# A change to a kernel

A Trainium2 kernel in raw Bass. Each change is traced through the code before it is run; then its result is given, and at the end why.

## The inputs

From the reference program:

~~~python
D_MODEL = 4096
BATCH = 1
SEQ = 256
DEPTH = 1
D_SSM = D_MODEL // 2
SSM_GROUP = 16
N_GROUPS = D_SSM // SSM_GROUP
STATE = 64
DT_MIN = 1e-3
DT_MAX = 1e-1
HEAD_DIM = 128
D_ATTN = D_MODEL // 2
N_HEADS = D_ATTN // (2 * HEAD_DIM)
Q_BLOCK = 128
SUBLN_EPS = 1e-5
N_BUCKETS = 32
MAX_DISTANCE = 128
EPS = 1e-6
N_IN = 2 * D_SSM + 4 * D_ATTN + 2 * D_MODEL
NEG_INF = -1e30
kernel_name = 'hybrid_s5_diffattn_adaln_block'
_drawn_inputs = setup_inputs
def setup_inputs(seed: int = 0) -> dict:
    key = jax.random.key(seed)
    ks = jax.random.split(key, 32)
    f32 = jnp.float32
    def nrm(k, shape, scale):
        return jax.random.normal(k, shape, f32) * scale
    L = DEPTH
    lam_re = -0.5 + nrm(ks[6], (L, N_GROUPS, STATE), 0.01)
    lam_im = (math.pi * jnp.arange(STATE, dtype=f32))[None, None, :] + nrm(ks[7], (L, N_GROUPS, STATE), 0.01)
    log_dt = jax.random.uniform(ks[8], (L, N_GROUPS), f32, math.log(DT_MIN), math.log(DT_MAX))
    return {
        'x': nrm(ks[0], (BATCH, SEQ, D_MODEL), 1.0),
        'c': nrm(ks[1], (BATCH, D_MODEL), 1.0),
        'norm_g': 1.0 + nrm(ks[2], (L, D_MODEL), 0.02),
        'w_ada': nrm(ks[3], (L, D_MODEL, 3 * D_MODEL), 0.5 * D_MODEL ** -0.5),
        'b_ada': nrm(ks[4], (L, 3 * D_MODEL), 0.02),
        'w_in': nrm(ks[5], (L, D_MODEL, N_IN), D_MODEL ** -0.5),
        'ssm_lambda_re': lam_re,
        'ssm_lambda_im': lam_im,
        'ssm_log_dt': log_dt,
        'ssm_b_re': nrm(ks[9], (L, N_GROUPS, STATE, SSM_GROUP), (0.5 / SSM_GROUP) ** 0.5),
        'ssm_b_im': nrm(ks[10], (L, N_GROUPS, STATE, SSM_GROUP), (0.5 / SSM_GROUP) ** 0.5),
        'ssm_c_re': nrm(ks[11], (L, N_GROUPS, SSM_GROUP, STATE), (0.5 / STATE) ** 0.5),
        'ssm_c_im': nrm(ks[12], (L, N_GROUPS, SSM_GROUP, STATE), (0.5 / STATE) ** 0.5),
        'ssm_d': nrm(ks[13], (L, N_GROUPS, SSM_GROUP), 1.0),
        'w_glu': nrm(ks[14], (L, D_SSM, D_SSM), D_SSM ** -0.5),
        'lambda_q1': nrm(ks[15], (L, HEAD_DIM), 0.1),
        'lambda_k1': nrm(ks[16], (L, HEAD_DIM), 0.1),
        'lambda_q2': nrm(ks[17], (L, HEAD_DIM), 0.1),
        'lambda_k2': nrm(ks[18], (L, HEAD_DIM), 0.1),
        'subln_g': 1.0 + nrm(ks[19], (L, 2 * HEAD_DIM), 0.02),
        'w_out_ssm': nrm(ks[20], (L, D_SSM, D_MODEL), D_SSM ** -0.5),
        'w_out_attn': nrm(ks[21], (L, D_ATTN, D_MODEL), D_ATTN ** -0.5),
        'w_o': nrm(ks[22], (L, D_MODEL, D_MODEL), D_MODEL ** -0.5),
        'rel_bias': nrm(ks[23], (N_BUCKETS, N_HEADS), 0.5),
        'final_g': 1.0 + nrm(ks[24], (D_MODEL,), 0.02),
    }
def setup_inputs(seed=0):
    import zlib
    import numpy as np
    out = dict(_drawn_inputs(seed))
    spreads = {}
    factors = {'norm_g': 8.0,
     'b_ada': 6.498,
     'ssm_lambda_re': 64.0,
     'ssm_lambda_im': 64.0,
     'ssm_log_dt': 64.0,
     'ssm_b_re': 64.0,
     'ssm_b_im': 64.0,
     'ssm_c_re': 64.0,
     'ssm_c_im': 64.0,
     'w_glu': 3.971,
     'lambda_q1': 8.0,
     'lambda_k1': 8.0,
     'lambda_q2': 64.0,
     'lambda_k2': 58.596,
     'subln_g': 27.837,
     'final_g': 8.23}
    for name, (base, spread) in spreads.items():
        noise = np.random.default_rng([zlib.crc32(name.encode()), seed]).standard_normal(out[name].shape)
        drawn = base * np.exp(spread * noise) if base else spread * noise
        out[name] = __import__('jax').numpy.asarray(drawn.astype(out[name].dtype))
    for name, factor in factors.items():
        out[name] = (out[name] * factor).astype(out[name].dtype)
    return out
~~~

## The kernel

This version passes the check below. Parts that the changes do not touch are left out, as marked.

~~~python
from contextlib import ExitStack
import math
import concourse.bass as bass
from concourse import mybir
F32 = mybir.dt.float32
F32R = mybir.dt.float32r
ALU = mybir.AluOpType
ACT = mybir.ActivationFunctionType
AX = mybir.AxisListType
P = 128
TOK = 256
NH = TOK // P
D = 4096
KT = D // P
CB = 512
UT = 4
UPB = KT // UT
RING = 4
# ... lines 19 to 21 left out
BLK_A, BLK_B, BLK_C = 4, 20, 16
SHIFT_SCALE = 2 * D
ADA_CB = 1024
ADA_UNITS = D // (2 * P)
NADA = SHIFT_SCALE // ADA_CB
R0 = NADA * ADA_UNITS
# ... lines 28 to 35 stand in the diff
W_F = W_E + 8 * UPB
ADA_C = (D // ADA_CB) * ADA_UNITS
ROUND = 1.5 * 2.0 ** 23
# ... lines 39 to 47 left out
def build(nc, x, c_col, g_col, w_ada, bada_col, bada_gate, w_in, lam_re, lam_im, log_dt,
# ... lines 49 to 51 left out
    with ctx:
        def sb(name, shape, dt=F32):
            return ctx.enter_context(nc.sbuf_tensor(name, shape, dt))
        def sem(name):
            return ctx.enter_context(nc.semaphore(name))
        raw = sb("raw", [P, RING, UT, CB])
        w_hi = sb("w_hi", [P, 2, UT, CB], F32R)
        w_lo = sb("w_lo", [P, 2, UT, CB], F32R)
# ... lines 60 to 62 left out
        stage = sb("stage", [P, 2, NH, CB])
        work = sb("work", [P, 9216])
        ident = sb("ident", [P, P])
# ... lines 66 to 75 left out
        bank = [ctx.enter_context(nc.psum_tensor(f"bank{i}", [P, CB], F32)) for i in range(8)]
        def carve(base, off, shape):
            n = 1
            for s in shape:
                n *= s
            ap = base[:, off:off + n]
            if len(shape) == 1:
                return ap
            names = "abcd"[:len(shape)]
            return ap.rearrange(f"p ({' '.join(names)}) -> p {' '.join(names)}",
                                **{k: v for k, v in zip(names, shape)})
        def wk(off, *shape):
            return carve(work, off, shape)
        featf = feat[:, :, :].rearrange("p k t -> p (k t)")
        xs = carve(featf, 0, (NH, D))
        bb = wk(0, 2, 16, ST)
        adacc = wk(2048, 2, ADA_CB)
        hf = wk(4096, 2, UT, TOK)
        coef_l = wk(6144, 2, 16, ST)
        b_ld = carve(stage[:, :, :, :].rearrange("p b h c -> p (b h c)"), 0, (2, 16, ST))
        npar = wk(8192, 1024)
        PH, LO, FR = wk(2048, 2, TOK), wk(2560, 2, TOK), wk(3072, 2, TOK)
        FA = wk(3584, TOK)
        T1, T2, HH = wk(5632, 2, TOK), wk(6144, 2, TOK), wk(6656, 2, TOK)
        bd = wk(7168, 2, 2, 2, ST)
# ... lines 101 to 107 stand in the diff
        q_in, k_in, v_in, za_in, bias_in = (wk(1024 + 512 * i, NH, TOK) for i in range(5))
        qT, kT = wk(3584, 2, TOK), wk(4096, 2, TOK)
        sc = wk(4608, 2, 2, TOK)
        at = wk(5632, 2, TOK)
        aT = wk(6144, 2, TOK)
        ya = wk(6656, 2, TOK)
        szA = wk(7168, 2, TOK)
        subg = wk(7680, TOK)
        grow = wk(7936, ADA_CB)
        ysT = wk(0, 16, TOK)
        zs, sz, sig, ys = (wk(4096 + 1024 * i, NH, CB) for i in range(4))
        ga, gs, part, mrg = (wk(4096 + 1024 * i, NH, CB) for i in range(4))
        obuf = carve(featf, 0, (NH, D))
        xb = wk(0, 2, NH, CB)
        gate_b = wk(2048, 2, CB)
        fg = wk(3072, D)
        junk = wk(7168, NH, CB)
        proj_d = nc.dram_tensor("proj_scratch", (TOK, NIN), F32, kind="Internal").ap()
# ... lines 126 to 129 left out
        raw_full = [sem(f"raw_full{i}") for i in range(RING)]
        raw_used = sem("raw_used")
        h_done = sem("h_done")
        pe_used = sem("pe_used")
# ... lines 134 to 143 left out
        bb_ready = sem("bb_ready")
        acc_ready = sem("acc_ready")
        ada_mm = sem("ada_mm")
# ... lines 147 to 152 stand in the diff
        trig_ready = sem("trig_ready")
        prod_ready = sem("prod_ready")
        bd_ready = sem("bd_ready")
# ... lines 156 to 178 left out
        w_in_v = w_in.rearrange("(u t p) (b c) -> b u p t c", t=UT, p=P, c=CB)
        w_glu_v = w_glu.rearrange("(u t p) (b c) -> b u p t c", t=UT, p=P, c=CB)
        w_oss_v = w_oss.rearrange("(u t p) (b c) -> b u p t c", t=UT, p=P, c=CB)
        w_oat_v = w_oat.rearrange("(u t p) (b c) -> b u p t c", t=UT, p=P, c=CB)
        w_o_v = w_o.rearrange("(u t p) (b c) -> b u p t c", t=UT, p=P, c=CB)
        ada_v = w_ada.rearrange("(u t p) (b c) -> b u p t c", t=2, p=P, c=ADA_CB)
        proj_v = proj_d.rearrange("(h p) (b c) -> b p h c", p=P, c=CB)
        proj_h = proj_d.rearrange("(h p) (b c) -> b p h c", p=P, c=TOK)
        x_v = x.rearrange("(h p) (b c) -> b p h c", p=P, c=CB)
        out_v = out.rearrange("(h p) (b c) -> b p h c", p=P, c=CB)
# ... lines 189 to 194 left out
        def at_unit(v, b, u):
            if isinstance(b, int) and isinstance(u, int):
                return v[b, u]
            if isinstance(b, int):
                return v[b, bass.ds(u, 1)].rearrange("o p t c -> (o p) t c")
            if isinstance(u, int):
                return v[bass.ds(b, 1), u].rearrange("o p t c -> (o p) t c")
            return v[bass.ds(b, 1), bass.ds(u, 1)].rearrange("o q p t c -> (o q p) t c")
        raw_ada = raw[:, :, :, :].rearrange("p r t c -> p r (t c)").rearrange("p r (t c) -> p r t c", c=ADA_CB)
# ... lines 204 to 215 stand in the diff
            sp.dma_start(ident[:, :], ident_in).then_inc(cons_in, 16)
            sp.dma_start(cact[:, :], c_col).then_inc(cons_in, 16)
            sp.dma_start(npar[:, 0:64], lam_re).then_inc(cons_in, 16)
            sp.dma_start(npar[:, 64:128], lam_im).then_inc(cons_in, 16)
            sp.dma_start(small[:, 0:1], log_dt).then_inc(cons_in, 16)
            def load(r, slot, dst, src):
                sp.wait_ge(raw_used, r + 1)
                sp.dma_start(dst, src).then_inc(raw_full[slot], 16)
            def load_unit(r, slot, src):
# ... lines 225 to 244 stand in the diff
                        loc = 24 * rr + v + (v + 1) // 2
                        load_unit(cb * 48 + (R0 + W_C + loc), loc % RING,
                                  at_unit(w_in_v, cb * 4 + (BLK_A + BLK_B + 2 * rr + v // UPB), v % UPB))
                        if v % 2 == 0:
                            load_ada(cb * 48 + (R0 + W_C + loc + 1), (loc + 1) % RING,
                                     at_unit(ada_v, cb + NADA, 8 * rr + v // 2))
            for w in range(W_D, W_E):
                r = ring_of(w)
                load_unit(r, r % RING, w_glu_v[(w - W_D) // UT, (w - W_D) % UT])
            with sp.Fori(0, 8) as j:
                for u in range(UPB):
                    v = w_oat_v if u < UT else w_oss_v
                    load_unit(j * UPB + (ring_of(W_E) + u), u % RING, at_unit(v, j, u % UT))
            with sp.Fori(0, 8) as j:
                for u in range(UPB):
                    load_unit(j * UPB + (ring_of(W_F) + u), u % RING, at_unit(w_o_v, j, u))
            sp.wait_ge(out_st, 16 * 8)
        @block.gpsimd
        def _(pool):
# ... lines 264 to 270 left out
            for k, src in enumerate((b_re, b_im)):
# ... lines 272 to 280 left out
            for h in range(NH):
# ... lines 282 to 308 left out
            nc.gpsimd.tensor_tensor(bb[:, 1, :, :], bb[:, 1, :, :], bre, ALU.add).then_inc(bb_ready, 1)
            pool.drain()
            pool.wait_ge(hf_ready, UPB)
# ... lines 312 to 357 left out
            with pool.Fori(1, 7) as i:
                for j in range(8):
# ... lines 360 to 365 stand in the diff
            pool.dma_start(subg, rows(subln_g, TOK)).then_inc(ba_in, 16)
            def head_loads(h, first):
# ... lines 368 to 376 left out
                for qb in range(NH):
# ... lines 378 to 389 left out
            def gate_out(cb):
                pool.wait_ge(gate_row, cb + 1)
                pool.dma_start(block_row(gate_v, cb), grow[0:1, :]).then_inc(gate_st, 16)
                pool.wait_ge(gate_st, cb * 16 + 16)
            pool.dma_start(grow[0:1, :], bg_v[0]).then_inc(bg_in, 16)
            head_loads(0, True)
            with pool.Fori(0, HEADS // 2 - 1) as cb:
                head_loads(cb * 2 + 1, False)
                head_loads(cb * 2 + 2, False)
                gate_out(cb)
                pool.dma_start(grow[0:1, :], block_row(bg_v, cb + 1)).then_inc(bg_in, 16)
# ... lines 401 to 403 left out
            for j in range(4):
                if j:
                    pool.wait_ge(ys_sb, j)
                pool.dma_start(zs, at_block(proj_v, 4 + j)).then_inc(zs_in, 16)
            pool.wait_ge(ys_sb, 4)
            pool.wait_ge(stored, 16 * 36)
            for j in range(8):
                if j:
                    pool.wait_ge(ga_used, j)
                pool.dma_start(ga, at_block(proj_v, 32 + j)).then_inc(ga_in, 16)
                if j:
                    pool.wait_ge(m_sb, j)
                pool.dma_start(gs, at_block(proj_v, 24 + j)).then_inc(gs_in, 16)
            pool.wait_ge(m_pe, 8)
            for j in range(8):
# ... lines 419 to 421 left out
                pool.dma_start(gate_b[:, j % 2, :], bass.AP(gate_d.tensor, j * CB, [[0, P], [1, CB]])
# ... lines 423 to 426 left out
        def _(act):
            for h in range(NH):
# ... lines 429 to 444 left out
            for h in range(NH):
# ... lines 446 to 448 left out
            def high(w, slot, hb, full):
                act.wait_ge(raw_full[slot], full)
                if not (isinstance(w, int) and w < 2):
                    act.wait_ge(pe_used, w - 1)
                nc.scalar.activation(w_hi[:, hb, :, :], raw[:, slot, :, :], ACT.Copy).then_inc(h_done, 1)
            def turns(r):
                return (r // RING + 1) * 16
            def evac(b, par, pe_count, pair=None):
                act.wait_ge(pe_used, pe_count)
                pair = par if pair is None else pair
                for hh in range(NH):
                    last = nc.scalar.activation(stage[:, par, hh, :], bank[2 * pair + hh][:, :], ACT.Copy)
                last.then_inc(acc_free_a, 1)
            def store(b, par, n):
# ... lines 463 to 465 left out
                act.dma_start(at_block(proj_v, b), stage[:, par, :, :]).then_inc(stored, 16)
            def products(s, buf):
                for k, dst in enumerate((PH, LO)):
# ... lines 469 to 474 stand in the diff
                for gi in range(2):
                    g = c * 2 + gi
# ... lines 477 to 479 left out
                    for t in range(UT):
                        k = UT * gi + t
                        last = nc.scalar.activation(hf[:, gi, t, :],
                                                    bank[6 + t // 2][:, TOK * (t % 2):TOK * (t % 2 + 1)],
# ... lines 484 to 501 stand in the diff
                s = i * 8 + j
                buf = j % 2
# ... lines 504 to 507 left out
                nc.scalar.activation(sinb[:, buf, :], FR[:, buf, :], ACT.Sin, scale=2 * PI)
# ... lines 509 to 512 left out
            def tanh(n):
                act.wait_ge(tanh_in, n)
                nc.scalar.activation(gl[:, 1, :], gl[:, 0, :], ACT.Tanh,
                                     scale=math.sqrt(2 / PI)).then_inc(tanh_out, 1)
            def act_b(i, first):
# ... lines 518 to 534 stand in the diff
            def act_pair(i, j, first):
                trig(i, j, first)
                if not (isinstance(i, int) and i == 7 and j >= 6):
                    products(i * 8 + (j + 2), j % 2)
                if j == 2 and not first:
                    tanh(i * 2)
                if j == 6:
                    tanh(i * 2 + 1)
            act_b(0, True)
# ... lines 544 to 560 stand in the diff
                    for v in range(2 * UPB):
                        loc = 24 * rr + v + (v + 1) // 2
                        w = cb * 32 + (W_C + 16 * rr + v)
# ... lines 564 to 570 stand in the diff
                                                 scale=HD ** -0.5)
                            nc.scalar.activation(kT.rearrange("p m t -> p (m t)"), bank[5][:, :],
                                                 ACT.Copy).then_inc(qk_sb, 1)
# ... lines 574 to 583 left out
                        if v == 10:
                            act.wait_ge(at_pe, h1)
                            nc.scalar.activation(aT.rearrange("p m t -> p (m t)"), bank[4][:, :],
                                                 ACT.Copy).then_inc(at_t, 1)
# ... lines 588 to 595 left out
                        if v == 15:
                            act.wait_ge(ya_pe, h1)
                            nc.scalar.activation(feat[:, bass.ds(cb * 4 + (16 + 2 * rr), 2), :].rearrange("p k t -> p (k t)"),
                                                 bank[5][:, :], ACT.Copy).then_inc(yaT_sb, 1)
            with act.Fori(0, HEADS // 2) as cb:
                act_c(cb)
            def sig_prev(j):
                act.wait_ge(pe_used, W_D + UT * (j + 1))
                if j:
                    act.wait_ge(ys_sb, j)
                for hh in range(NH):
                    last = nc.scalar.activation(sig[:, hh, :], bank[2 * (j % 2) + hh][:, :], ACT.Sigmoid)
# ... lines 608 to 610 left out
            def ysT_copy(j):
                act.wait_ge(ys_pe, j + 1)
                for k in range(2):
                    last = nc.scalar.activation(ysT[:, 4 * j + 2 * k:4 * j + 2 * k + 2, :].rearrange("p k t -> p (k t)"),
                                                bank[6 + k][:, :], ACT.Copy)
                last.then_inc(feat_sb, 1)
            for j in range(4):
                for u in range(UT):
                    w = W_D + UT * j + u
# ... lines 620 to 626 stand in the diff
                        ysT_copy(j - 1)
            def mT_copy(j):
                act.wait_ge(m_pe, j + 1)
                for k in range(2):
                    last = nc.scalar.activation(feat[:, 4 * j + 2 * k:4 * j + 2 * k + 2, :].rearrange("p k t -> p (k t)"),
                                                bank[4 + k][:, :], ACT.Copy)
# ... lines 633 to 636 left out
            for j in range(8):
                for u in range(UPB):
                    w = W_E + UPB * j + u
                    high(w, w % RING, w % 2, turns(ring_of(w)))
# ... lines 641 to 652 left out
            def squares(j):
                act.wait_ge(o_sb, j + 1)
                for hh in range(NH):
                    last = nc.scalar.activation(junk[:, hh, :], obuf[:, hh, CB * j:CB * (j + 1)], ACT.Square,
                                                accum_out=small[:, 40 + 8 * hh + j:41 + 8 * hh + j])
                last.then_inc(o_sq, 1)
                act.drain()
            for j in range(8):
                for u in range(UPB):
                    w = W_F + UPB * j + u
                    high(w, w % RING, w % 2, turns(ring_of(w)))
# ... lines 664 to 674 left out
            for j in range(8):
                act.wait_ge(f_out, j + 1)
                act.dma_start(out_v[j], obuf[:, :, CB * j:CB * (j + 1)]).then_inc(out_st, 16)
        @block.vector
        def _(dve):
# ... lines 680 to 692 left out
            def ada(c, a0, a1):
                for a in range(a0, a1):
                    k, u = a // ADA_UNITS, a % ADA_UNITS
                    n, r = 2 * c + k, ring_ada(c, a)
                    if u == 0 and n >= 2:
                        dve.wait_ge(ada_mm, n - 1)
                    ada_unit(r % RING, 16 * (r // RING + 1), adacc[:, k, :], 2 * u, u == 0)
                    if u == ADA_UNITS - 1:
                        dve.drain().then_inc(acc_ready, 1)
# ... lines 702 to 761 left out
            ada(0, 4, 8)
# ... lines 763 to 774 left out
            def low(w, slot, hb):
                dve.wait_ge(h_done, w + 1)
                V.tensor_tensor(w_lo[:, hb, :, :], raw[:, slot, :, :], w_hi[:, hb, :, :].bitcast(F32),
                                ALU.subtract).then_inc(raw_used, 1)
            def split(src, k0, pe_count):
                if pe_count:
                    dve.wait_ge(pe_used, pe_count)
# ... lines 782 to 791 left out
            def columns(c):
                dve.wait_ge(ada_mm, 2 * c + 2)
                if c:
                    dve.wait_ge(hf_ready, 2 * c)
# ... lines 796 to 798 left out
                dve.drain()
                V.scalar_tensor_tensor(sc8[:, :], sc8[:, :], 1.0, g_sb[:, at8], ALU.add,
                                       ALU.mult).then_inc(mod_ready, 1)
# ... lines 802 to 810 stand in the diff
                columns(c - 1)
# ... lines 812 to 821 stand in the diff
            columns(NC0 - 1)
# ... lines 823 to 831 stand in the diff
                dve.wait_ge(trig_ready, s + 1)
                dve.wait_ge(x_pe, s + 1)
                bx = bank[4 + buf][:, :].rearrange("p (a t) -> p a t", a=2)
                cos2 = cosb[:, buf, :].unsqueeze(1).to_broadcast([P, 2, TOK])
                sin2 = sinb[:, buf, :].unsqueeze(1).to_broadcast([P, 2, TOK])
                V.tensor_tensor(T1, bx, cos2, ALU.mult)
                V.tensor_tensor(T2, bx, sin2, ALU.mult).then_inc(x_used, 1)
                dve.drain()
                V.tensor_tensor(T1[:, 0, :], T1[:, 0, :], T2[:, 1, :], ALU.add)
                V.tensor_tensor(T1[:, 1, :], T1[:, 1, :], T2[:, 0, :], ALU.subtract)
                dve.drain()
                r = rot[:, 2, bass.ds(s, 1)] if not isinstance(s, int) else rot[:, 2, s:s + 1]
                for a in range(2):
                    V.tensor_tensor_scan(HH[:, a, :], r.to_broadcast([P, TOK]), T1[:, a, :], 0.0,
                                         ALU.mult, ALU.add)
                dve.drain()
                if not first:
                    dve.wait_ge(y_pe, s - 1)
                V.tensor_tensor(hcb[:, buf, :, :], HH, cos2, ALU.mult)
                V.tensor_tensor(hsb[:, buf, :, :], HH, sin2, ALU.mult).then_inc(hcs_ready, 1)
            def y_evac(sup):
                dve.wait_ge(y_pe, sup * 4 + 4)
                if isinstance(sup, int):
                    f, dd = feat[:, sup:sup + 1, :].rearrange("p k t -> p (k t)"), dcol[:, sup:sup + 1]
                else:
                    f, dd = feat[:, bass.ds(sup, 1), :].rearrange("p k t -> p (k t)"), dcol[:, bass.ds(sup, 1)]
                V.scalar_tensor_tensor(gl[:, 2, :], f, dd, bank[6][:, 0:TOK], ALU.mult, ALU.add).then_inc(y_used, 1)
                dve.drain()
                V.tensor_tensor(gl[:, 0, :], gl[:, 2, :], gl[:, 2, :], ALU.mult)
                dve.drain()
                V.tensor_scalar(gl[:, 0, :], gl[:, 0, :], 0.044715, 1.0, ALU.mult, ALU.add)
                dve.drain()
                V.tensor_tensor(gl[:, 0, :], gl[:, 0, :], gl[:, 2, :], ALU.mult).then_inc(tanh_in, 1)
            def y_gelu(sup):
                dve.wait_ge(tanh_out, sup + 1)
                f = (feat[:, sup:sup + 1, :] if isinstance(sup, int) else feat[:, bass.ds(sup, 1), :]
                     ).rearrange("p k t -> p (k t)")
                V.scalar_tensor_tensor(gl[:, 0, :], gl[:, 1, :], 1.0, gl[:, 2, :], ALU.add, ALU.mult)
                dve.drain()
                V.tensor_scalar(f, gl[:, 0, :], 0.5, None, ALU.mult).then_inc(gelu_done, 1)
# ... lines 872 to 878 stand in the diff
                        j = v // 2
                        if not (first and j == 0):
                            scan_pair(i * 8 + (j - 1), (j - 1) % 2, first and j <= 2)
                        if j == 5:
                            y_evac(i * 2)
                        if j == 6:
                            y_gelu(i * 2)
                        if j == 1 and not first:
                            y_evac(i * 2 - 1)
                        if j == 2 and not first:
                            y_gelu(i * 2 - 1)
# ... lines 890 to 906 stand in the diff
                    for v in range(2 * UPB):
                        loc = 24 * rr + v + (v + 1) // 2
                        low(cb * 32 + (W_C + 16 * rr + v), loc % RING, v % 2)
                        if v % 2 == 0:
                            first = rr == 0 and v == 0
                            rl = R0 + W_C + loc + 1
                            ada_unit(rl % RING, cb * (48 * 4) + 16 * (rl // RING + 1), gacc,
                                     2 * (8 * rr + v // 2), first)
                            if rr == 1 and v == 14:
# ... lines 916 to 926 left out
                        if v == 7:
# ... lines 928 to 938 left out
                            for qb in range(2):
                                last = V.scalar_tensor_tensor(at[:, qb, :], sc[:, qb, 1, :],
# ... lines 941 to 956 left out
                dve.wait_ge(gate_pe, cb + 1)
                dve.wait_ge(bg_in, cb * 16 + 16)
# ... lines 959 to 982 left out
            def merge_prev(j):
                dve.wait_ge(pe_used, W_E + UPB * (j + 1))
# ... lines 985 to 993 left out
            for j in range(8):
                for u in range(UPB):
# ... lines 996 to 1008 left out
                    if u == 5:
                        dve.wait_ge(pe_used, W_E + UPB * j + UT)
# ... lines 1011 to 1015 left out
            def out_prev(j):
                dve.wait_ge(pe_used, W_F + UPB * (j + 1))
# ... lines 1018 to 1046 left out
            for j in range(8):
                for hh in range(NH):
                    o = obuf[:, hh, CB * j:CB * (j + 1)]
                    last = V.scalar_tensor_tensor(o, o, small[:, 36 + hh:37 + hh], fg[:, CB * j:CB * (j + 1)],
# ... lines 1051 to 1053 left out
        def _(pe):
            T = nc.tensor
# ... lines 1056 to 1058 left out
            for k in range(3):
                T.transpose(bank[1][:, G * k:G * (k + 1)], ph[:, k, :], ident[:, :])
            pe.wait_ge(misc_in, 16 * 10)
            T.matmul(bank[2][0:HEADS, 0:TOK], hf[0:32, 1, 0, 0:HEADS],
                     hf[0:32, 0, 0, :], start=True, stop=True).then_inc(pe_misc, 1)
            def unit(w, ring, hb, k0, pair, first, last, stat):
                pe.wait_ge(raw_used, ring + (RING + 1))
                if stat:
                    pe.wait_ge(stat_ready, stat)
                for t in range(UT):
                    for hh in range(NH):
                        acc = bank[2 * pair + hh][:, :]
                        cols = slice(P * hh, P * (hh + 1))
                        s_hi, s_lo = a_hi[:, k0 + t, cols], a_lo[:, k0 + t, cols]
                        T.matmul(acc, s_hi, w_hi[:, hb, t, :], start=first and t == 0, stop=False)
                        T.matmul(acc, s_hi, w_lo[:, hb, t, :], start=False, stop=False)
                        ins = T.matmul(acc, s_lo, w_hi[:, hb, t, :], start=False, stop=last and t == UT - 1)
                ins.then_inc(pe_used, 1)
            def acc_wait(a):
                if not (isinstance(a, int) and a < 2):
                    pe.wait_ge(acc_free_a, a - 1)
            def xt(g):
                if g:
                    pe.wait_ge(hf_ready, g)
                for t in range(UT):
                    kt = UT * g + t
                    for h in range(NH):
                        o = TOK * (t % 2) + P * h
                        last = T.transpose(bank[6 + t // 2][:, o:o + P], xs[:, h, P * kt:P * (kt + 1)], ident[:, :])
                last.then_inc(xt_pe, 1)
            def ut(b):
                pe.wait_ge(acc_free_a, b + 1)
                if b:
                    pe.wait_ge(ut_done, b)
                for t in range(UT):
                    for h in range(NH):
# ... lines 1095 to 1103 stand in the diff
                        last = T.matmul(bank[7][:, 8 * n + k:8 * n + k + 1], adacc[:, n, P * k:P * (k + 1)],
                                        ones[:, 0:1], start=True, stop=True)
                    last.then_inc(ada_mm, 1)
# ... lines 1107 to 1121 stand in the diff
            def x_mm(s, sup, j, first):
                buf = j % 2
                pe.wait_ge(bd_ready, s + 1)
# ... lines 1125 to 1128 left out
                for k in range(2):
                    last = T.matmul(bank[4 + buf][:, TOK * k:TOK * (k + 1)],
# ... lines 1131 to 1133 left out
            def y_mm(s, q, buf, sup_wait):
                pe.wait_ge(hcs_ready, s + 1)
                pe.wait_ge(cst_ready, s + 1)
                if sup_wait is not None:
                    pe.wait_ge(y_used, sup_wait)
                for k, (m, hb, a) in enumerate(((0, hcb, 0), (3, hcb, 1), (3, hsb, 0), (2, hsb, 1))):
                    last = T.matmul(bank[6][32 * q:32 * q + 32, 0:TOK], cst[:, q, m, :], hb[:, buf, a, :],
                                    start=k == 0, stop=k == 3)
                last.then_inc(y_pe, 1)
            def pe_b(i, first):
                for v in range(2 * UPB):
# ... lines 1145 to 1151 stand in the diff
                        ut(3)
                    if v % 2 == 0:
                        if first and j == 4:
                            pe.wait_ge(ut_done, 4)
                        x_mm(i * 8 + j, i * 2 + j // 4, j, first)
                    elif not (first and j == 0):
# ... lines 1158 to 1162 left out
                        if j == 1 and not first:
                            wait = i * 2
                        y_mm(i * 8 + (j - 1), (j - 1) % 4, (j - 1) % 2, wait)
# ... lines 1166 to 1178 stand in the diff
                    for v in range(2 * UPB):
                        bl, u = v // UPB, v % UPB
                        loc = 24 * rr + v + (v + 1) // 2
                        if u == 0:
                            acc_wait(cb * 4 + (24 + 2 * rr + bl))
                        unit(None, cb * 48 + (R0 + W_C + loc), v % 2, UT * u, bl, u == 0, u == UPB - 1, 0)
                        if v == 0:
                            pe.wait_ge(qk_in, h1 * 32)
                            for src, pb in ((q_in, bank[4]), (k_in, bank[5])):
                                for m in range(2):
                                    for h in range(NH):
                                        last = T.transpose(pb[:, TOK * m + P * h:TOK * m + P * (h + 1)],
                                                           src[:, h, P * m:P * (m + 1)], ident[:, :])
                            last.then_inc(qk_pe, 1)
                        if v == 3:
                            pe.wait_ge(qk_sb, h1)
                            for qb in range(2):
                                for m in range(2):
                                    last = T.matmul(bank[6 + qb][:, TOK * m:TOK * (m + 1)],
                                                    qT[:, m, P * qb:P * (qb + 1)], kT[:, m, :], start=True, stop=True)
                            last.then_inc(s_pe, 1)
                        if v == 8:
                            pe.wait_ge(at_sb, h1)
                            for kk in range(2):
                                for qb in range(2):
                                    last = T.transpose(bank[4][:, TOK * kk + P * qb:TOK * kk + P * (qb + 1)],
                                                       at[:, qb, P * kk:P * (kk + 1)], ident[:, :])
                            last.then_inc(at_pe, 1)
                        if v == 10:
                            pe.wait_ge(at_t, h1)
                            pe.wait_ge(va_in, h1 * 16)
                            for qb in range(2):
                                for kk in range(2):
                                    last = T.matmul(bank[6 + qb][:, 0:TOK], aT[:, kk, P * qb:P * (qb + 1)],
                                                    v_in[:, kk, :], start=kk == 0, stop=kk == 1)
                            last.then_inc(o_pe, 1)
                        if v == 13:
                            pe.wait_ge(ya_sb, h1)
                            for ct in range(2):
                                for h in range(NH):
                                    last = T.transpose(bank[5][:, TOK * ct + P * h:TOK * ct + P * (h + 1)],
                                                       ya[:, h, P * ct:P * (ct + 1)], ident[:, :])
                            last.then_inc(ya_pe, 1)
                        if rr == 1 and v == 14:
                            pe.wait_ge(gacc_ready, cb + 1)
                            for k in range(2):
                                last = T.matmul(bank[(4, 7)[k]][0:1, :], ones[:, 0:1], gacc[:, CB * k:CB * (k + 1)],
# ... lines 1226 to 1236 left out
            for j in range(4):
                acc_wait(40 + j)
# ... lines 1239 to 1262 left out
            def pe_e(j):
                for u in range(UPB):
                    if u % UT == 0:
                        if isinstance(j, int):
                            acc_wait(44 + u // UT)
# ... lines 1268 to 1334 left out
~~~

## The check

Each version is built for the chip and then run in the instruction-level simulator with its race detector on. The run must end, and the outputs must be finite and agree with the reference within bounds. A version can fail by a data race, a semaphore race, a deadlock, NaN or inf, wrong values, a read of memory that it has not written, or a refusal by the build. The simulator fills memory that was never written with NaN and refuses most reads of bytes that still belong to an earlier tile. The race detector takes semaphore waits and drains, with what follows from them, as order. Queue order serves between TensorE's matmuls and transposes, except in the row-tile case below; on another engine it does not order a compute instruction's write after an earlier compute instruction's read, whatever the distance. It also counts as data races, when nothing orders them, two engines on one PSUM bank and 32-partition quadrant, reads included; two matmuls from different row tiles of one tiling mode into one bank and quadrant; and two Pool instructions in which different Q7 cores both read or both write the same 16 partitions, the cores being counted from each operand's start partition. A wait on an engine's compute instruction covers its earlier compute instructions. Most reads of SBUF or PSUM bytes last written under another tensor's name are refused, padding included.

## Change 1, to the kernel above

~~~diff
--- before.py
+++ after.py
@@ -28,8 +28,18 @@
 NC0 = D // ADA_CB
 BLK_0 = 3
 CH_W = 2 * BLK_0
-CH_R = 2 * ADA_UNITS + CH_W
-W_AT = [4 + 2 * v for v in range(CH_W)]
+EARLY = {1: (20, 21), 2: (22, 23)}
+K_EARLY = {c: 2 * (c + 1) for c in EARLY}
+EARLY_OF = {b: K_EARLY[c] for c in EARLY for b in EARLY[c]}
+N_EARLY = sum(EARLY_OF.values())
+TURN = [[(v % BLK_0, 2 * c + v // BLK_0) for v in range(CH_W)]
+        + [(b, k) for b in EARLY.get(c, ()) for k in range(K_EARLY.get(c, 0))] for c in range(NC0)]
+TURN_AT = [[4 + 2 * v for v in range(CH_W)]
+           + [16 + 15 * e // (len(t) - CH_W) for e in range(len(t) - CH_W)] for t in TURN]
+TURN_W = [sum(len(t) for t in TURN[:c]) for c in range(NC0)]
+W_A3 = UPB * BLK_0 + N_EARLY
+W_B = W_A3 + UPB
+W_B2 = W_B + UPB * 16
 W_C = UPB * (BLK_A + BLK_B)
 W_D = W_C + UPB * BLK_C
 W_E = W_D + 4 * UT
@@ -101,7 +111,8 @@
         cst = wk(7936, 4, 4, 32)
         gl = wk(8448, 3, TOK)
         cosb = carve(featf, 4096, (2, TOK))
-        sinb = carve(featf, 5120, (2, TOK))
+        sinb = carve(featf, 4608, (2, TOK))
+        early = [carve(featf, 5120, (NH, CB)), wk(4096, NH, CB)]
         hcb = carve(featf, 6144, (2, 2, TOK))
         hsb = carve(featf, 7168, (2, 2, TOK))
         gacc = wk(0, ADA_CB)
@@ -147,6 +158,9 @@
         xt_pe = sem("xt_pe")
         hf_ready = sem("hf_ready")
         staged = sem("staged")
+        early_free = sem("early_free")
+        early_st = sem("early_st")
+        early_in = sem("early_in")
         stored = sem("stored")
         ut_pe, ut_done = sem("ut_pe"), sem("ut_done")
         frac_ready = sem("frac_ready")
@@ -204,12 +218,15 @@
         def ring_ada(c, a):
             if c == 0:
                 return a
-            return 2 * ADA_UNITS + CH_R * (c - 1) + a + sum(at < a for at in W_AT)
+            return 2 * ADA_UNITS * c + TURN_W[c - 1] + a + sum(at < a for at in TURN_AT[c - 1])
         def ring_of(w):
-            if w < BLK_0 * UPB:
-                c, v = w // CH_W, w % CH_W
-                return ring_ada(c + 1, W_AT[v]) + 1 if c < NC0 - 1 else 2 * ADA_UNITS + CH_R * c + v
+            if w < W_A3:
+                c = max(c for c in range(NC0) if TURN_W[c] <= w)
+                v = w - TURN_W[c]
+                return ring_ada(c + 1, TURN_AT[c][v]) + 1 + TURN_AT[c][:v].count(TURN_AT[c][v]) if c < NC0 - 1 else R0 + w
             return R0 + w if w < W_C else (R0 + w + ADA_C if w >= W_D else None)
+        LATE = [(b, u) for b in range(20, 24) for u in range(EARLY_OF[b], UPB)]
+        LATE_AT = [LATE.index((b, EARLY_OF[b])) for b in range(20, 24)]
         block = ctx.enter_context(nc.Block())
         @block.sync
         def _(sp):
@@ -225,20 +242,24 @@
                 load(r, slot, raw[:, slot, :, :], src)
             def load_ada(r, slot, src):
                 load(r, slot, raw_ada[:, slot, :, :], src)
-            def chunk_weight(c, v):
-                r = ring_of(CH_W * c + v)
-                load_unit(r, r % RING, w_in_v[v % BLK_0, c * 2 + v // BLK_0])
+            def turn_unit(c, v):
+                r = ring_of(TURN_W[c] + v)
+                load_unit(r, r % RING, w_in_v[TURN[c][v]])
             for c in range(NC0):
                 for a in range(2 * ADA_UNITS):
                     r = ring_ada(c, a)
                     load_ada(r, r % RING, ada_v[c + NC0 * (a // ADA_UNITS), a % ADA_UNITS])
-                    if c and a in W_AT:
-                        chunk_weight(c - 1, W_AT.index(a))
+                    if c:
+                        for v in range(len(TURN[c - 1])):
+                            if TURN_AT[c - 1][v] == a:
+                                turn_unit(c - 1, v)
             for v in range(CH_W):
-                chunk_weight(NC0 - 1, v)
-            with sp.Fori(BLK_0, BLK_A + BLK_B) as b:
+                turn_unit(NC0 - 1, v)
+            with sp.Fori(BLK_0, BLK_A + 16) as b:
                 for u in range(UPB):
-                    load_unit(b * UPB + (R0 + u), u % RING, at_unit(w_in_v, b, u))
+                    load_unit(b * UPB + (R0 + N_EARLY + u), u % RING, at_unit(w_in_v, b, u))
+            for n, (b, u) in enumerate(LATE):
+                load_unit(R0 + W_B2 + n, n % RING, w_in_v[b, u])
             with sp.Fori(0, HEADS // 2) as cb:
                 for rr in range(2):
                     for v in range(2 * UPB):
@@ -360,6 +381,11 @@
                     tables(i, j, False, False)
             for j in range(8):
                 tables(7, j, False, True)
+            pool.wait_ge(early_st, 16 * 4)
+            for n in range(4):
+                if n >= 2:
+                    pool.wait_ge(pe_used, W_B2 + LATE_AT[n - 2] + 1)
+                pool.dma_start(early[n % 2], proj_v[20 + n]).then_inc(early_in, 16)
             pool.wait_ge(gelu_done, 16)
             pool.wait_ge(bias_io, 16 * HEADS)
             skew_v = skew_d[:, 0:P * 512].rearrange("h (p j) -> h p j", j=512)
@@ -469,6 +495,17 @@
                     ph = rot[:, k, bass.ds(s, 1)] if not isinstance(s, int) else rot[:, k, s:s + 1]
                     ins = nc.scalar.activation(dst[:, buf, :], tv[:, :], ACT.Copy, scale=ph)
                 ins.then_inc(prod_ready, 1)
+            def early_out(b, w):
+                n = b - 20
+                act.wait_ge(pe_used, w + 1)
+                if n >= 2:
+                    act.wait_ge(early_st, 16 * (n - 1))
+                for hh in range(NH):
+                    nc.scalar.activation(stage[:, n % 2, hh, :], bank[6 + hh][:, :], ACT.Copy)
+                act.drain().then_inc(early_free, 1)
+                if n:
+                    act.wait_ge(early_st, 16 * n)
+                act.dma_start(proj_v[b], stage[:, n % 2, :, :]).then_inc(early_st, 16)
             act.wait_ge(dist_io, 16)
             for c in range(NC0):
                 act.wait_ge(mod_ready, c + 1)
@@ -484,18 +521,25 @@
                                                     ACT.Identity, scale=sc8[:, k:k + 1], bias=sh8[:, k:k + 1])
                     last.then_inc(hf_ready, 1)
                     for v in range(BLK_0 * gi, BLK_0 * (gi + 1)):
-                        w = CH_W * c + v
+                        w = TURN_W[c] + v
                         high(w, ring_of(w) % RING, v % 2, turns(ring_of(w)))
-            act.wait_ge(bb_ready, 1)
+                if c == 1:
+                    act.wait_ge(bb_ready, 1)
+                for v in range(CH_W, len(TURN[c])):
+                    w, (b, k) = TURN_W[c] + v, TURN[c][v]
+                    high(w, ring_of(w) % RING, w % 2, turns(ring_of(w)))
+                    if k == EARLY_OF[b] - 1:
+                        early_out(b, w)
             for u in range(UPB):
-                w = UPB * BLK_0 + u
+                w = W_A3 + u
                 high(w, w % RING, w % 2, turns(R0 + w))
                 if u == 0:
+                    act.wait_ge(early_st, 16 * 4)
                     evac(0, 0, w - 2, 0)
                     evac(1, 1, w - 1, 1)
                 if u == 4:
                     act.wait_ge(ut_pe, 1)
-                    evac(2, 0, UPB * BLK_0, 2)
+                    evac(2, 0, W_A3, 2)
                 if u in (5, 6):
                     products(u - 5, u - 5)
             def trig(i, j, first):
@@ -518,17 +562,17 @@
                 for bl in range(2):
                     for u in range(UPB):
                         v = UPB * bl + u
-                        w = i * 16 + (UPB * BLK_A + v)
-                        high(w, v % RING, v % 2, i * 64 + turns(R0 + UPB * BLK_A + v))
+                        w = i * 16 + (W_B + v)
+                        high(w, v % RING, v % 2, i * 64 + turns(R0 + W_B + v))
                         if u == 1:
                             b = i * 2 + (BLK_A + bl - 1)
                             par = (bl + 1) % 2
                             if first and bl == 0:
                                 act.wait_ge(ut_pe, 2)
-                                evac(b, par, UPB * BLK_A)
+                                evac(b, par, W_B)
                             else:
                                 act.wait_ge(ut_pe, 3 if first else 4)
-                                evac(b, par, i * 16 + UPB * (BLK_A + bl))
+                                evac(b, par, i * 16 + (W_B + UPB * bl))
                                 store(b, par, i * 2 + (bl - 1))
                         if v % 2:
                             act_pair(i, v // 2, first)
@@ -544,17 +588,16 @@
             with act.Fori(1, 7) as i:
                 act_b(i, False)
             act_b(7, False)
-            def plain_evac(b, par, nstored):
-                evac(b, par, (b + 1) * UPB)
+            def plain_evac(b, par, pe_count, nstored):
+                evac(b, par, pe_count)
                 store(b, par, nstored)
-            for bl in range(4):
-                for u in range(UPB):
-                    w = UPB * (20 + bl) + u
-                    high(w, u % RING, u % 2, turns(R0 + w))
-                    if u == 1:
-                        plain_evac(19 + bl, (19 + bl) % 2, 15 + bl)
-                    if bl == 0 and u == 5:
-                        tanh(16)
+            for n, (b, u) in enumerate(LATE):
+                w = W_B2 + n
+                high(w, n % RING, w % 2, turns(R0 + w))
+                if u == EARLY_OF[b] + 1:
+                    plain_evac(b - 1, (b - 1) % 2, w - 1, b - 5)
+                if n == 5:
+                    tanh(16)
             def act_c(cb):
                 for rr in range(2):
                     h1 = cb * 2 + (rr + 1)
@@ -564,7 +607,7 @@
                         high(w, loc % RING, v % 2, cb * (48 * 4) + turns(R0 + W_C + loc))
                         if v % UPB == 1:
                             b = cb * 4 + (23 + 2 * rr + v // UPB)
-                            plain_evac(b, (1 + v // UPB) % 2, cb * 4 + (19 + 2 * rr + v // UPB))
+                            plain_evac(b, (1 + v // UPB) % 2, (b + 1) * UPB, cb * 4 + (19 + 2 * rr + v // UPB))
                         if v == 2:
                             act.wait_ge(qk_pe, h1)
                             nc.scalar.activation(qT.rearrange("p m t -> p (m t)"), bank[4][:, :], ACT.Copy,
@@ -620,7 +663,7 @@
                     high(w, w % RING, w % 2, turns(ring_of(w)))
                     if u == 1:
                         if j == 0:
-                            plain_evac(39, 1, 35)
+                            plain_evac(39, 1, W_D, 35)
                         else:
                             sig_prev(j - 1)
                     if u == 3 and j:
@@ -802,9 +845,9 @@
             def group(g):
                 dve.wait_ge(hf_ready, g + 1)
                 split(hf[:, g % 2, :, :], UT * g, 0)
-            def chunk_low(c, v):
-                w = CH_W * c + v
-                low(w, ring_of(w) % RING, v % 2)
+            def turn_low(c, v):
+                w = TURN_W[c] + v
+                low(w, ring_of(w) % RING, w % 2)
             ada(0, 8, 2 * ADA_UNITS)
             for c in range(1, NC0):
                 ada(c, 0, 1)
@@ -812,10 +855,10 @@
                 ada(c, 1, 3)
                 group(2 * c - 2)
                 done = 3
-                for v in range(CH_W):
-                    ada(c, done, W_AT[v] + 1)
-                    chunk_low(c - 1, v)
-                    done = W_AT[v] + 1
+                for v, a in enumerate(TURN_AT[c - 1]):
+                    ada(c, done, a + 1)
+                    turn_low(c - 1, v)
+                    done = a + 1
                     if v == BLK_0 - 1:
                         group(2 * c - 1)
                 ada(c, done, 2 * ADA_UNITS)
@@ -823,9 +866,9 @@
             for gi in range(2):
                 group(2 * NC0 - 2 + gi)
                 for v in range(BLK_0 * gi, BLK_0 * (gi + 1)):
-                    chunk_low(NC0 - 1, v)
+                    turn_low(NC0 - 1, v)
             for u in range(UPB):
-                low(UPB * BLK_0 + u, u % RING, u % 2)
+                low(W_A3 + u, u % RING, u % 2)
                 if u in (3, 5, 7):
                     ut_copy((u - 3) // 2)
             def scan_pair(s, buf, first):
@@ -872,7 +915,7 @@
                 dve.drain()
             def dve_b(i, first):
                 for v in range(2 * UPB):
-                    low(i * 16 + (UPB * BLK_A + v), v % RING, v % 2)
+                    low(i * 16 + (W_B + v), v % RING, v % 2)
                     if first and v == 3:
                         ut_copy(3)
                     if v % 2:
@@ -890,17 +933,14 @@
             dve_b(0, True)
             with dve.Fori(1, 8) as i:
                 dve_b(i, False)
-            for bl in range(4):
-                for u in range(UPB):
-                    w = UPB * (20 + bl) + u
-                    low(w, u % RING, u % 2)
-                    if bl == 0:
-                        if u == 1:
-                            scan_pair(63, 1, False)
-                        if u == 3:
-                            y_evac(15)
-                        if u == 6:
-                            y_gelu(15)
+            for n in range(len(LATE)):
+                low(W_B2 + n, n % RING, n % 2)
+                if n == 1:
+                    scan_pair(63, 1, False)
+                if n == 3:
+                    y_evac(15)
+                if n == 6:
+                    y_gelu(15)
             with dve.Fori(0, HEADS // 2) as cb:
                 for rr in range(2):
                     h1 = cb * 2 + (rr + 1)
@@ -1095,9 +1135,12 @@
                         o = TOK * (t % 2) + P * h
                         last = T.transpose(bank[6 + t // 2][:, o:o + P], stage[:, b % 2, h, P * t:P * (t + 1)], ident[:, :])
                 last.then_inc(ut_pe, 1)
+            EARLY_END = {c + 1: EARLY[c][-1] - 19 for c in EARLY}
             for c in range(NC0):
                 if c:
                     pe.wait_ge(hf_ready, 2 * c)
+                if c in EARLY_END:
+                    pe.wait_ge(early_free, EARLY_END[c])
                 for n in range(2):
                     pe.wait_ge(acc_ready, 2 * c + n + 1)
                     for k in range(ADA_CB // P):
@@ -1107,15 +1150,22 @@
                 pe.wait_ge(x_scaled, 1)
                 pe.wait_ge(mod_ready, c + 1)
                 for v in range(CH_W):
-                    g, w = 2 * c + v // BLK_0, CH_W * c + v
+                    g, w = 2 * c + v // BLK_0, TURN_W[c] + v
                     if v == 0:
                         xt(g)
                     if v == 1:
                         xt(g + 1)
                     unit(w, ring_of(w), w % 2, UT * g, v % BLK_0, g == 0, g == UPB - 1, g + 1)
+                for v in range(CH_W, len(TURN[c])):
+                    w, (b, k) = TURN_W[c] + v, TURN[c][v]
+                    if k == 0 and b > EARLY[c][0]:
+                        pe.wait_ge(early_free, b - 20)
+                    elif k == 0:
+                        pe.wait_ge(hf_ready, 2 * c + 2)
+                    unit(w, ring_of(w), w % 2, UT * k, 3, k == 0, k == EARLY_OF[b] - 1, 0)
             acc_wait(BLK_0)
             for u in range(UPB):
-                w = UPB * BLK_0 + u
+                w = W_A3 + u
                 unit(w, ring_of(w), w % 2, UT * u, BLK_0 % 2, u == 0, u == UPB - 1, 0)
                 if u in (1, 3, 5):
                     ut((u - 1) // 2)
@@ -1145,7 +1195,7 @@
                     bl, u = v // UPB, v % UPB
                     if u == 0:
                         acc_wait(i * 2 + (BLK_A + bl))
-                    w = i * 16 + (UPB * BLK_A + v)
+                    w = i * 16 + (W_B + v)
                     unit(w, w + R0, v % 2, UT * u, bl, u == 0, u == UPB - 1, 0)
                     j = v // 2
                     if first and v == 2:
@@ -1166,13 +1216,17 @@
             pe_b(0, True)
             with pe.Fori(1, 8) as i:
                 pe_b(i, False)
-            for bl in range(4):
-                acc_wait(20 + bl)
-                for u in range(UPB):
-                    w = UPB * (20 + bl) + u
-                    unit(w, w + R0, u % 2, UT * u, bl % 2, u == 0, u == UPB - 1, 0)
-                    if bl == 0 and u == 1:
-                        y_mm(63, 3, 1, None)
+            for n, (b, u) in enumerate(LATE):
+                w, k = W_B2 + n, b - 20
+                if n == LATE_AT[k]:
+                    acc_wait(b)
+                    pe.wait_ge(early_in, 16 * (k + 1))
+                    for hh in range(NH):
+                        T.matmul(bank[2 * (b % 2) + hh][:, :], ident[:, :], early[k % 2][:, hh, :],
+                                 start=True, stop=False)
+                unit(w, w + R0, n % 2, UT * u, b % 2, False, u == UPB - 1, 0)
+                if n == 1:
+                    y_mm(63, 3, 1, None)
             with pe.Fori(0, HEADS // 2) as cb:
                 for rr in range(2):
                     h1 = cb * 2 + (rr + 1)
~~~

### Trace

1. Hunks in order.
 - Constants: `EARLY`, `TURN`, `TURN_AT`, `TURN_W`, `W_A3`, `W_B`, `W_B2`.
 - `sinb` moves to featf 4608. `early` takes featf 5120..6144 and work 4096..5120.
 - New semaphores `early_free`, `early_st`, `early_in`.
 - `ring_ada`, `ring_of`, `LATE`, `LATE_AT`; SP load order.
 - Pool: four DMAs from `proj_v[20 + n]` into `early`, on `early_in`.
 - ACT: `early_out` (banks 6, 7 to `stage` to DRAM), earlier `bb_ready`, new counts, `LATE` loop.
 - DVE: `turn_low`, new counts.
 - PE: `EARLY_END`, early units on pair 3, identity matmuls reloading the partial sums, `LATE` loop.

2. Constants. `NC0` is 4 and `ADA_UNITS` is 16. `K_EARLY` is {1: 4, 2: 6}, so `N_EARLY` is 20. Turn lengths are 6, 14, 18, 6 and `TURN_W` is 0, 6, 20, 38. `W_A3` = 44, `W_B` = 52, `W_B2` = 180. `LATE` has 4+4+2+2 = 12 units, reaching 192 = `W_C`. `LATE_AT` is [0, 4, 8, 10]. No count is lost.

3. Ring numbers. The extras of turn 1 sit at 16, 17, 19, 21, 23, 25, 27, 29. Those of turn 2 are 16..19, 21..24, 26..29. All are distinct, so the `.count` term is 0. `ring_of(38)` = 166, which equals 128 ada units plus 38 weights. The first Fori trip, b=3, gives 24+128+20 = 172 = R0+44, slot 0. The last, b=19, u=7, gives 307, and `LATE` starts at 308, slot 0. DVE runs `ada(c, done, a + 1)` and then `turn_low(c - 1, v)`, the order of the loads. In the B loop the slot base is R0+W_B = 180, divisible by 4, and 16 units add 64 per slot. This closes.

4. Could early units collide in banks 6 and 7? Turn 1's first extra waits `pe.wait_ge(hf_ready, 2 * c + 2)`, so ACT has finished reading the transposes. Block 21 waits `early_free` 1 and block 23 waits 3. `EARLY_END` is {2: 2, 3: 4}, so the next column matmuls into bank 7 wait for both copies. DVE's bank 7 reads in `columns` precede `mod_ready`, which PE waits on. The activations are ready: block 20 takes groups 0..3 at c=1, block 22 takes 0..5 at c=2, and the six units before them waited for those groups. Closed.

5. Does `early_out` deadlock or race in `stage`? Block 20 ends at w=15, and ACT issues `high(15)` before `act.wait_ge(pe_used, 16)`. DVE can do low 15 inside `ada(2, ...)`, whose accumulator waits are met by PE's c=1 columns. PE can then finish unit 15. For block 22, n=2, the copy waits `early_st` 16, so stage half 0 is free. `act.drain()` precedes the DMA. `if n: act.wait_ge(early_st, 16 * n)` leaves at most one of these stores in flight, so each partial wait has one meaning. `b_ld` in `stage` is covered by `bb_ready` at c==1. Pool's lines leading to that increment are partly left out; the printed part shows its `hf_ready` wait only afterwards. `evac(0, 0, ...)` follows `early_st` 64.

6. Evacuation counts. At w=44, `evac(0, 0, w - 2, 0)` waits 42, after unit 41 of block 0. Block 1 waits 43 and block 2 waits 44. In `LATE`, the evacuation of block 19 occurs at n=5's predecessor: u == 5 for b=20 is n=1, so w-1 = 180. Block 20 is evacuated at n=5 with 184, block 21 at n=9 with 188, and block 22 at n=11 with 190. Block 23 is evacuated in `act_c` with 192. All match. `acc_wait(22)` at n=8 needs `evac(20)`, issued at n=5.

7. Space of `early`. featf 5120..6144 lies between the moved `sinb` (ending at 5120) and `hcb` at 6144. Its old contents, `xs`, are finished when `hf_ready` reaches 8, on which Pool waits. work 4096..5120 was `hf`; `FA` ends at 3840 and `T1` starts at 5632. The tables' own waits are left out, so the order after DVE's last `hf` read rests partly on those lines. Later `kT` at 4096 and `sc` at 4608 follow PE's reads: `kT` visibly waits `qk_pe`, while the writer of `sc` is left out. The bytes keep the names `feat` and `work`.

8. Reload arithmetic. The identity matmul has `start=True`, the units have `first=False`, and the banks are pair b%2. Partial plus remaining units gives the full sum. Reuse of the two buffers: n=2 waits `pe_used` 181, after PE's first read of `early[0]`. n=3 waits 185, after the read of `early[1]`. These WAR edges hold.

9. Does `early_in` identify which reload landed? Pool issues n=0 into `early[0]` and n=1 into `early[1]` with no wait between, since only `if n >= 2:` waits. Both end in `.then_inc(early_in, 16)`. PE for k=0 waits `early_in` 16, then reads `early[0]`. Nothing holds DMA 1's increment back until DMA 0 is complete or PE's wait is done. The value 16 can therefore come from DMA 1 alone, or from parts of both.

10. Might the shared Pool queue supply the order? The Trainium skill's DMA page says that nothing orders DMAs across the 16 engines, and that two in flight on one semaphore can satisfy a wait before the earlier has landed. It calls for one semaphore per in-flight slot. Queue order does not close the question.

11. The second pair has the same form. DMA 2 may issue at `pe_used` 181 and DMA 3 at 185. PE reaches 185 without waiting for DMA 2, since k=1 asks only for 32. For k=2 the wait is 48, with DMAs 2 and 3 both possibly in flight. The ACT-side stores carry a serializing wait; these loads carry none. The read of `early[0]` is thus also not firmly ordered after its own write, but that follows from the ambiguous wait.

12. Remaining order. PE's wait for `early_in` does not block Pool's first two loads. Pool's n=2 wait needs unit 180, whose prerequisites include only DMA 0. Completion of `gelu_done` uses DVE's n=6 and ACT's n=5 `tanh`. No cycle appears.

13. Weighing: indices, banks, counts and buffer reuse close on the printed lines, apart from the parts left out. The fault that stands is `pe.wait_ge(early_in, 16 * (k + 1))`, which increments of two concurrent loads can meet. It exists in program order on any schedule, first at k=0. A race-detector report on that semaphore is the likely first failure; a data race on `early` is its shadow.

Verdict before the run: it fails with a semaphore race (chance of passing: 17 in 100).

### Result

The version failed with a semaphore race.

~~~text
SemaphoreRace: PE (I-8643) waits for semaphore $129 early_in >= 16, which can be met by Pool (I-1711) (incremented it to 16) and also by Pool (I-1712) (incremented it to 32): on hardware the wait may pass after either.
~~~

## Trying a fix

Step 9 found it: I-1711 and I-1712 are the loads n=0 and n=1, and either can meet PE's `early_in` >= 16. Step 11 has the second pair. Pool must await load n-1 before issuing load n, as `early_out` does with `early_st`.

~~~diff
--- before.py
+++ after.py
@@ -384,4 +384,6 @@
             pool.wait_ge(early_st, 16 * 4)
             for n in range(4):
+                if n:
+                    pool.wait_ge(early_in, 16 * n)
                 if n >= 2:
                     pool.wait_ge(pe_used, W_B2 + LATE_AT[n - 2] + 1)
~~~

Each load's increment now follows the completion of all earlier loads, so PE's counts 16, 32, 48 and 64 each name one load. The new waits need only DMAs already issued, so they add no cycle. No semaphore or space is added. The remaining risk is a second fault hidden by the first, chiefly the reuse of work 4096..5120 after DVE's `hf` reads, where left-out table waits matter. Chance of passing: 83 in 100.

The patched version passed the check.

The run confirms that, with Pool's new wait, the simulator's check no longer finds a fault; the version was not run on a chip. The patch cures the fault: load n is issued only once loads 0 to n-1 have landed. It gives up the overlap of successive loads, n=0 with n=1 among them, although they fill different buffers. Pool's order after DVE's `hf` reads, which rested partly on left-out waits, also passed here.

## Why change 1 failed

The deciding rule is on the Trainium skill's DMA page: with two DMAs in flight on one semaphore, a wait can pass before the earlier one has landed. One load in flight at a time satisfies it, as one semaphore per slot would. Before the change blocks 20 to 23 were summed in PSUM without a break, so no reload needed ordering.

By that page a chip can be harmed too: the identity matmul may read `early[0]` before all its partial sums have landed, giving wrong sums. Not run on a chip.

The trace in hindsight. The forecast was right. Step 9 decided it, and step 10 closed the queue-order escape with the DMA page. Step 6 has false words: block 19's evacuation "occurs at n=5's predecessor"; the test `u == EARLY_OF[b] + 1` gives n=1, w=181, wait 180. Step 11 passes over loads 1 and 2, which race in the same way: load 2 needs only `pe_used` 181, so load 1 may still be in flight while PE has yet to wait for 32; the patch orders these two as well. Steps 5 and 7 leaned on left-out lines for `bb_ready`, the tables' waits and the writer of `sc`; the patched version keeps those placements, so under the simulator these doubts settle. Ring numbers, evacuation counts and the reload arithmetic pass there too.

To carry over. When DMAs share a completion semaphore, check that each DMA that a wait does not count is issued after that wait has passed, or after the DMAs that the wait counts have landed. If neither order holds, and nothing earlier already orders the waiting engine after the counted DMAs, the wait can pass before the counted DMAs have landed.
